# A change to a kernel

A Trainium2 kernel in raw Bass. Each change is traced through the code before it is run; then its result is given, and at the end why.

## The inputs

From the reference program:

~~~python
D_MODEL = 1024
BATCH = 1
SEQ = 1024
DEPTH = 1
DEC_BATCH = 8
DEC_SEQ = 1
PAST_LEN = 2048
PAGE_SIZE = 128
MLA_HEADS = 8
MLA_Q_RANK = 256
MLA_KV_RANK = 128
MLA_NOPE_DIM = 64
MLA_ROPE_DIM = 32
MLA_V_DIM = 64
MLA_LATENT = MLA_KV_RANK + MLA_ROPE_DIM
DIL_PATTERNS = ((128, 1), (512, 4), (2048, 16))
DIL_GROUP_HEADS = 4
DIL_HEADS = DIL_GROUP_HEADS * len(DIL_PATTERNS)
DIL_HEAD_DIM = 64
D_FF = 2816
ROPE_THETA = 10000.0
RMS_EPS = 1e-6
Q_BLOCK = 128
N_BRANCHES = 2
IN_SPLITS = (MLA_Q_RANK, MLA_KV_RANK, MLA_ROPE_DIM,
             DIL_HEADS * DIL_HEAD_DIM, DIL_HEADS * DIL_HEAD_DIM, DIL_HEADS * DIL_HEAD_DIM,
             N_BRANCHES * D_MODEL)
IN_COLS = sum(IN_SPLITS)
kernel_name = "mla_dilated_gated_macaron_step"
~~~

The reference program's inputs, by name, type and shape:

~~~text
x_prompt: float32 [1, 1024, 1024]
x_sample: float32 [8, 1, 1024]
cache_mla: float32 [1, 160, 128, 160]
cache_win0: float32 [1, 8, 128, 2, 4, 64]
cache_win1: float32 [1, 8, 512, 2, 4, 64]
cache_win2: float32 [1, 8, 2048, 2, 4, 64]
page_table: int32 [8, 16]
norm_ffn1: float32 [1, 1024]
ffn1_w_gate: float32 [1, 1024, 2816]
ffn1_w_up: float32 [1, 1024, 2816]
ffn1_w_down: float32 [1, 2816, 1024]
norm_mix: float32 [1, 1024]
w_in: float32 [1, 1024, 4768]
b_gate: float32 [1, 2048]
mla_q_norm: float32 [1, 256]
mla_kv_norm: float32 [1, 128]
mla_w_uq: float32 [1, 256, 768]
mla_w_uk: float32 [1, 128, 8, 64]
mla_w_uv: float32 [1, 128, 8, 64]
w_o_mla: float32 [1, 512, 1024]
w_o_dil: float32 [1, 256, 1024]
w_out: float32 [1, 1024, 1024]
norm_ffn2: float32 [1, 1024]
ffn2_w_gate: float32 [1, 1024, 2816]
ffn2_w_up: float32 [1, 1024, 2816]
ffn2_w_down: float32 [1, 2816, 1024]
norm_final: float32 [1024]
~~~

## The kernel

This version passes the check below. Parts that the changes do not touch are left out, as marked.

~~~python
from contextlib import ExitStack
import numpy as np
import concourse.bass as bass
from concourse import mybir
F32 = mybir.dt.float32
F32R = mybir.dt.float32r
BF16 = mybir.dt.bfloat16
U16 = mybir.dt.uint16
I32 = mybir.dt.int32
ALU = mybir.AluOpType
ACT = mybir.ActivationFunctionType
AX = mybir.AxisListType.X
P = 128
# ... lines 14 to 17 left out
TOK = SEQ + NS
# ... lines 19 to 29 left out
HD = 64
STRIDE = [1, 4, 8]
SLOT_HEAD = [0, 2, 1, 3]
MH = 8
# ... lines 34 to 36 left out
DSCALE = float(HD ** -0.5)
# ... lines 38 to 67 left out
def build(nc, io):
    with ExitStack() as ctx:
# ... lines 70 to 87 left out
        st_rden = sb("st_rden", [P, 8])
# ... lines 89 to 142 left out
        probs = [at(61568, "probs0", [P, 1024]), at(74304, "probs1", [P, 1024])]
        om_hi = at(82560, "om_hi", [P, 4, TOK], F32R)
        om_lo = at(99072, "om_lo", [P, 4, TOK], F32R)
# ... lines 146 to 153 left out
        wukT = at(74496, "wukT", [64, MH * P])
        wuv = at(78592, "wuv", [P, MH * 64])
# ... lines 156 to 169 left out
        u_d = at(73984, "u_d", [NS * GH, 3, NG * HD])
        n_d = at(76288, "n_d", [NS * GH, 16])
        qk_n = at(76352, "qk_n", [NS * GH, NG * HD])
# ... lines 173 to 194 left out
        ps = ctx.enter_context(nc.psum_tensor("ps", [P, 8, 512], F32))
# ... lines 196 to 254 left out
        pT_ready = sem("pT_ready")
        pT_even = sem("pT_even")
        pT_odd = sem("pT_odd")
        pv_ready = sem("pv_ready")
        rden_done = sem("rden_done")
        p_scaled = sem("p_scaled")
        om_hi_done = sem("om_hi_done")
        om_done = sem("om_done")
        dec_landed = sem("dec_landed")
# ... lines 264 to 342 left out
        def prev_tile(g, n):
            return (g == 0 and n > 0) or (g == 1 and n % 2 == 1)
        def n_act_read(c, t):
            if c < 2:
                return 2 * t + c + 1
            return 3 * (c if c < 3 else c - 1) + t + 1
        def n_dve_read(c, t):
            return 3 * (c - 4) + t + 1
        N_VST = [4 + 2 * NG, 4]
        def n_rope_add(e):
            return 4 * (e // 3) + e % 3 + 1 + (e % 3 == 2)
        STEPS = [(h, n) for n in range(8) for h in range(2)]
        PT_GROUPS = []
        for s, (h, n) in enumerate(STEPS):
            for a in range(0, n + 1, 4):
                PT_GROUPS.append((s, a, min(4, n + 1 - a)))
# ... lines 359 to 364 stand in the diff
        def pj_dve_count(j):
            return 9 * (j // 10) + (8 if j % 10 == 8 else min(j % 10 + 1, 9))
        def pT_done(k):
            last = GROUP_OF[4 * (k % 4) + 3][-1] + 1
            return 12 * (k // 4) + (last + 1) // 2, 12 * (k // 4) + last // 2
        def filler(S):
            i, s = divmod(S, 16)
            j = None
# ... lines 373 to 382 stand in the diff
            _, k, kbs = filler(S)
            return k if k is not None and kbs[-1] == 2 * (k % 4) + 1 else None
        def latent_slot(b):
            return (b + NS // 2) % NS
        GSTEPS = [(g, n) for g in range(NG) for n in range(8)]
        V_SLOT = [U_V % RING, (U_V + 1) % RING, (U_V + 2) % RING, (U_V + 3) % RING]
        def by_sequence(z):
            return z.rearrange("p (b x) -> p b x", x=136)[:, :, 0:MH].rearrange("p b h -> p h b")
        DD_N, DD_T, DD_X, DD_P, DD_LAST = 8, 9, 10, 11, 12
        DD_PARTS = {DD_LAST: range(0, 3), DD_LAST + 2: range(3, 6), DD_LAST + 4: range(6, NS)}
        DD_S = [ps[0:32, 6, 256:384], ps[0:32, 6, 384:512], ps[0:32, 7, 256:384]]
        win_in = [io["cache_win0"], io["cache_win1"], io["cache_win2"]]
        win_out = [io["win0_out"], io["win1_out"], io["win2_out"]]
        block = ctx.enter_context(nc.Block())
        @block.sync
        def _(sp):
            def load_unit(n, s):
                sp.dma_start(raw[:, s], io["wstream"][bass.ds(n, 1)].rearrange("a p c -> p (a c)")
# ... lines 401 to 405 left out
            def load_x(t, chunks=slice(0, KD), landed=None):
                sp.dma_start(x[:, chunks, tile(t)], io["xT"].rearrange("m p t -> p m t")[:, chunks, tile(t)]
# ... lines 408 to 410 left out
            sp.dma_start(ones[:], io["ones"]).then_inc(norm_const_landed, 16)
            sp.dma_start(gains[:], io["gains"]).then_inc(norm_const_landed, 16)
# ... lines 413 to 416 left out
            for dst, src in ((ident, "ident"), (identb.bitcast(U16), "identb"), (masks.bitcast(U16), "masks"),
                             (rope_m, "rope_m"), (rope_c, "rope_c"), (rope_s, "rope_s"), (seq_mask, "seq_mask"),
                             (pages, "pages")):
                sp.dma_start(dst[:], io[src]).then_inc(const_landed, 16)
# ... lines 421 to 423 left out
            for part in ((0, N2A), (N2A, N2)):
# ... lines 425 to 429 left out
                if part[0] == 0:
                    sp.wait_ge(down_evac, 2 + 24 * NPAIR)
                    sp.dma_start(io["x_mid"], x[:].rearrange("p m t -> p (m t)")).then_inc(x_kept, 16)
# ... lines 433 to 437 left out
            sp.wait_ge(rope_add, 4 * 12)
            sp.wait_ge(v_ready, 9)
            sp.dma_start(pw_raw[:], io["pairw"][0]).then_inc(pw_landed, 16)
            sp.wait_ge(proj_ready, 96)
            for p in range(4):
                if p < 3:
                    sp.wait_ge(pw_split, p + 1)
                    sp.dma_start(pw_raw[:], io["pairw"][p + 1]).then_inc(pw_landed, 16)
                if p == 2:
                    sp.wait_ge(pj_ready, 40)
                with sp.Fori(0, NPG) as j:
                    for k in range(2):
                        page = sp.value_load(pages[0:1, bass.ds(2 * j + (2 * NPG * p + k), 1)], min_val=0,
                                             max_val=io["cache_mla"].shape[1] - 1)
                        sp.dma_start(latn[:, bass.ds(2 * j + (NPG * latent_slot(2 * p) + k), 1), :],
# ... lines 453 to 460 stand in the diff
                s = STRIDE[g]
                sp.dma_start(v_g[g % 2][:].rearrange("p (r b) c -> p r b c", r=s),
                             io["v_nat"][:, g * 256:(g + 1) * 256].rearrange("(b p r) c -> p r b c", p=P, r=s)
                             ).then_inc(g_landed[g % 2], 16)
            for s in range(3):
                sp.wait_ge(stored[s], 16 * 4)
            for s in range(2):
                sp.wait_ge(v_stored[s], 16 * N_VST[s])
            load_group(0)
            sp.wait_ge(snat_stored, 16 * 10)
            sp.wait_ge(latn_read, NS)
            for b in range(NS):
                sp.dma_start(q_b[:, b], io["q_nat"][b:b + 1].to_broadcast([P, NG * 256])).then_inc(kvd_landed[b], 16)
                for g, (w, d) in enumerate(GROUPS):
                    sp.dma_start(kv_d[:, g, b], win_in[g][b].rearrange("(i d) k h e -> d i (k h e)", d=d)[0]
                                 ).then_inc(kvd_landed[b], 16)
                if b == 1:
                    sp.wait_ge(om_done, OM_ALL)
                    for k, name in enumerate(("q_rows", "k_rows", "v_rows")):
                        sp.dma_start(u_d[:, k], io[name]).then_inc(qd_landed, 16)
                    load_group(1)
            def load_records(g):
                for k in range(NREC):
                    sp.wait_ge(rec_stored[k], 16 * (3 if g == 2 else 2))
                sp.dma_start(recs[:, g], io["rec"][g].rearrange("(n p) c -> p n c", p=P)).then_inc(recs_landed, 16)
            for s, (g, n) in enumerate(GSTEPS):
# ... lines 487 to 493 left out
                sp.dma_start(io["rec"][g][group_tile(g, n)], rec[:, s % NREC]).then_inc(rec_stored[s % NREC], 16)
# ... lines 495 to 497 left out
                if s == DD_LAST + 8:
                    for m in range(EARLY):
                        sp.dma_start(gate_a[m][:], io["gates"][m]).then_inc(ga_landed, 16)
# ... lines 501 to 509 left out
            for m in range(KD):
                for t in range(NT):
# ... lines 512 to 514 left out
                    sp.dma_start(sgt[:, j % 2, :, 0:TILES[t][1]],
                                 io["gates"].rearrange("(a m) p t -> m p a t", a=2)[m][:, :, tile(t)]
# ... lines 517 to 523 left out
                sp.dma_start(x[:, m], io["x_mid"][:, m * TOK:(m + 1) * TOK]).then_inc(x_back, 16)
# ... lines 525 to 540 left out
            for t in range(NT):
                sp.wait_ge(xn_done, 3 * 24 + KD * (t + 1))
                sp.dma_start(io["yT"].rearrange("m p t -> p m t")[:, :, tile(t)], x[:, :, tile(t)]
# ... lines 544 to 548 left out
        def _(pool):
# ... lines 550 to 614 left out
            for b in range(NS):
# ... lines 616 to 618 left out
                nc.gpsimd.tensor_tensor(qk_d[:, b % 2], kv_d[:, :, b, 0:256],
                                        q_b[:, b].rearrange("p (g c) -> p g c", g=NG), ALU.mult).then_inc(dd_pool, 1)
# ... lines 621 to 626 left out
        def _(pe):
            mm = nc.tensor.matmul
            def mm3(out, wh, wl, xh, xl, start, stop):
                a = mm(out, wh, xh, start=start, stop=False)
                mm(out, wh, xl, start=False, stop=False)
                return a, mm(out, wl, xh, start=False, stop=stop)
            def norm(q, t):
# ... lines 634 to 636 left out
                mm(ps[:, t, 0:TILES[t][1]], ones[:], acc[:, tile(t)], start=True, stop=True).then_inc(ss_ready, 1)
# ... lines 638 to 721 left out
            def mm3_tokens(out, k, cols, wh, wl, start, stop):
                a = mm(out, u_hi[:, k, cols], wh, start=start, stop=False)
                mm(out, u_lo[:, k, cols], wh, start=False, stop=False)
                return a, mm(out, u_hi[:, k, cols], wl, start=False, stop=stop)
            for i in range(9):
                cols = slice(i * P, i * P + P) if i < 8 else slice(TOK - P, TOK)
                out01, out2 = ps[:, 6 + i % 2, :], ps[:, 4 + i % 2, 0:256]
                def both(k0, k1):
                    for k in range(k0, k1):
# ... lines 731 to 733 left out
                        a, b = mm3_tokens(out01, k, cols, w_hi[:, V_SLOT[k // 2], part], w_lo[:, V_SLOT[k // 2], part],
# ... lines 735 to 737 left out
                def third():
                    if i == 0:
                        pe.wait_ge(split_done, U_V + 5)
                    for k in range(KD):
                        part = slice((k % 4) * 256, (k % 4) * 256 + 256)
                        a, b = mm3_tokens(out2, k, cols, wv_hi[:, k // 4, part], wv_lo[:, k // 4, part],
# ... lines 744 to 751 left out
                if i == 0:
# ... lines 753 to 755 left out
                    for k in range(6, KD):
                        part = slice((k % 2) * 512, (k % 2) * 512 + 512)
                        _, last = mm3_tokens(out01, k, cols, w_hi[:, V_SLOT[3], part], w_lo[:, V_SLOT[3], part],
# ... lines 759 to 763 left out
                if i == 3:
                    pe.wait_ge(small_sq, 3)
                    for t in range(NT):
                        mm(ps[:, t, 0:TILES[t][1]], ones[:], stage[:, 0, tile(t)], start=True, stop=False)
                        mm(ps[:, t, 0:TILES[t][1]], ones[:], stage[:, 1, tile(t)], start=False, stop=True
                           ).then_inc(small_ss, 1)
                if i in (3, 5):
                    for t in range(1) if i == 3 else range(1, NT):
                        if t > 0:
                            pe.wait_ge(small_std, t)
                        mm(ps[:, (3, 0, 1)[t], 0:TILES[t][1]], ones[:], stage[:, 2, tile(t)], start=True, stop=True
# ... lines 775 to 792 left out
            def projection(j, bank):
# ... lines 794 to 800 left out
                elif e < 8:
                    h, t = divmod(e - 2, NT)
                    for k in range(2):
                        cols = slice((2 * h + k) * P, (2 * h + k + 1) * P)
                        _, last = mm3(ps[:, bank, 0:TILES[t][1]], pw_hi[:, cols], pw_lo[:, cols],
                                      cq_hi[:, k, tile(t)], cq_lo[:, k, tile(t)], k == 0, k == 1)
                else:
                    for n in range(4):
                        out = ps[:, bank, n * P:(n + 1) * P]
                        cols = slice((4 * (e - 8) + n) * P, (4 * (e - 8) + n + 1) * P)
                        mm(out, ckv_hi[:, cols], pw_hi[:, 640:768], start=True, stop=False)
                        mm(out, ckv_lo[:, cols], pw_hi[:, 640:768], start=False, stop=False)
                        last = mm(out, ckv_hi[:, cols], pw_lo[:, 640:768], start=False, stop=True)
                last.then_inc(pj_ready, 1)
            def scores(S):
                i, s = divmod(S, 16)
                h, n = STEPS[s]
# ... lines 818 to 823 left out
                for a in range(0, n + 1, 4):
# ... lines 825 to 827 left out
                    last = mm(ps[:, bank, 0:w], qT[i % 2][h][:, n * P:(n + 1) * P], kT[i % 2][h][:, a * P:a * P + w],
                              start=True, stop=not diag)
                    if diag:
                        last = mm(ps[:, bank, w - P:w], identb[:], masks[:, P:2 * P], start=False, stop=True)
                last.then_inc(scores_ready, 1)
            def transposes(S):
                i, s = divmod(S, 16)
                pe.wait_ge(p_scaled, S + 1)
                for gr in GROUP_OF[s]:
                    _, a, w = PT_GROUPS[gr]
                    if 24 * i + gr >= 2:
                        pe.wait_ge(pT_odd if gr % 2 else pT_even, 12 * i + gr // 2)
                    for k in range(w):
                        last = nc.tensor.transpose(ps[:, 4 + gr % 2, k * P:(k + 1) * P],
                                                   probs[S % 2][:, (a + k) * P:(a + k + 1) * P], ident[:])
                    last.then_inc(pT_ready, 1)
            def values(k, kbs):
                i, g = divmod(k, 4)
                if kbs[0] == 0:
                    even, odd = pT_done(k)
                    pe.wait_ge(pT_even, even)
# ... lines 849 to 860 stand in the diff
                    last.then_inc(pv_ready, 1)
            for j in range(10):
                if 2 <= j < 8:
                    pe.wait_ge(act_read, A0 + 42 + (j - 2) + 1)
                if j == 8:
                    pe.wait_ge(pj_act, pj_act_count(1))
                    pe.wait_ge(pj_dve, pj_dve_count(1))
                projection(j, 6 + j if j < 2 else j - 2)
            scores(0)
            for S in range(N_MLA):
                if S < N_MLA - 1:
                    scores(S + 1)
                j, k, kbs = filler(S)
                if j is not None:
                    pe.wait_ge(pj_act, pj_act_count(j - 1))
                    pe.wait_ge(pj_dve, pj_dve_count(j - 1))
# ... lines 877 to 883 stand in the diff
                b, k = divmod(u, 4)
                if k == 0 and b % 2 == 0:
                    pe.wait_ge(latn_landed[b // 2], 16 * 2 * NPG)
                if k == 0:
                    pe.wait_ge(kr_packed, b + 1)
                if u >= 2:
                    pe.wait_ge(lt_lo_done, 2 * (u - 1))
                for j in range(4):
                    page = 4 * k + j
                    nc.tensor.transpose(ps[:, 4 + u % 2, j * P:(j + 1) * P], latn[:, latent_slot(b) * NPG + page, 0:P], ident[:])
                    last = nc.tensor.transpose(ps[0:96, 6 + u % 2, j * P:(j + 1) * P], kr_nat[:, b % 2, page], ident[:])
                last.then_inc(lt_ready, 1)
            pe.wait_ge(om_done, OM_MLA)
            latents_T(0)
            latents_T(1)
            pe.wait_ge(dec_landed, 32)
            pe.wait_ge(qs_kept, 10)
            for h in range(MH):
                last = mm(ps[:, 0, h * NS:(h + 1) * NS], wukT[:, h * P:(h + 1) * P], qs_all[0:64, h],
# ... lines 903 to 906 left out
            for u in range(4 * NS):
# ... lines 908 to 913 left out
                mm(out, z_hi[:, z], lt_hi[:, u % 4], start=b == 0, stop=False)
                mm(out, z_lo[:, z], lt_hi[:, u % 4], start=False, stop=False)
                mm(out, z_hi[:, z], lt_lo[:, u % 4], start=False, stop=False)
                mm(out, z_rope[:, z], krm[:, u % 4], start=False, stop=b == NS - 1).then_inc(lat_read, 1)
            mm(ps[0:64, 4, 0:NS], qabs[:].rearrange("p b h -> p (b h)"), ckv_s[:], start=True, stop=False)
            dm.by(mm(ps[0:64, 4, 0:NS], q_rope[:].rearrange("p b h -> p (b h)"), kr_s[:], start=False, stop=True))
# ... lines 920 to 928 left out
            for b in range(NS):
                out = ps[0:MH, b // 4, (b % 4) * P:(b % 4 + 1) * P]
                heads = slice(b * MH, (b + 1) * MH)
                mm(out, s_newT[:, heads], ckv_nat[:], start=True, stop=False)
                for j in range(NPG):
                    last = mm(out, dprobsT[:, j, heads], latn[:, latent_slot(b) * NPG + j, 0:P], start=False, stop=j == NPG - 1)
# ... lines 935 to 941 left out
            for h in range(MH):
                last = mm(ps[(h % 2) * 64:(h % 2) * 64 + 64, 3 + h % 2, (h // 2) * NS:(h // 2 + 1) * NS],
                          wuv[:, h * 64:(h + 1) * 64], olat[:, :, h], start=True, stop=True)
            dm.by(last)
            dd = Tally(dd_pe)
            def dsampled(s):
# ... lines 948 to 958 left out
                if s in DD_PARTS:
# ... lines 960 to 962 left out
                    for h in range(2):
                        for g in range(NG):
                            mm(ps[64 * h:64 * h + 64, 7, 384 + first:384 + end], u_d[:, 2, g * HD:(g + 1) * HD],
                               diag_d[:, g, first:end], start=g == 0, stop=False, skip_group_check=True)
                    for b in DD_PARTS[s]:
                        for c in range(2):
                            r = b * GH + 2 * c
                            for g in range(NG):
                                last = mm(ps[:, 7, 384 + r:386 + r], kv_d[:, g, b, 256 + c * P:256 + (c + 1) * P],
# ... lines 972 to 974 left out
            def gscores(s):
# ... lines 976 to 984 left out
                for j in (0, 2, 1, 3):
# ... lines 986 to 988 left out
                    mm(out, q_g[g % 2][rows, h // 2, n * P:(n + 1) * P], k_g[g % 2][rows, h // 2, k0:k0 + w],
                       start=j % 2 == 0, stop=False, skip_group_check=True)
                for half in range(2):
                    out = ps[:, 2 * (s % 2) + half, :].rearrange("p (j c) -> p j c", j=2)[:, :, 0:w]
                    last = mm(out, identb[:], mask.unsqueeze(1).to_broadcast([P, 2, w]), start=False, stop=True,
# ... lines 994 to 1008 left out
            def gvalues(s):
# ... lines 1010 to 1017 left out
                for j in range(GH):
                    h = SLOT_HEAD[j]
                    for k in range(2 if two else 1):
                        kt = n - 1 + k if two else n
                        last = mm(ps[:, 6 + s % 2, j * HD:(j + 1) * HD],
                                  gprobsT[:, s % 2, 256 * j + k * P:256 * j + k * P + P],
                                  v_g[g % 2][:, kt, h * HD:(h + 1) * HD], start=k == 0, stop=k == (1 if two else 0))
                last.then_inc(go_ready, 1)
            pe.wait_ge(om_done, OM_ALL)
# ... lines 1027 to 1035 left out
            def merge_mla(bank, m, t, release):
                s = (U_MIX + m) % RING
                for k in range(4):
                    a, b = mm3(ps[:, bank, 0:TILES[t][1]], w_hi[:, s, k * P:(k + 1) * P],
                               w_lo[:, s, k * P:(k + 1) * P], om_hi[:, k, tile(t)], om_lo[:, k, tile(t)],
# ... lines 1041 to 1105 left out
        def _(act):
# ... lines 1107 to 1114 left out
            def root(q, t):
# ... lines 1116 to 1118 left out
                A(rstd[:, tile(t)], ps[:, t, 0:TILES[t][1]], ACT.Sqrt, bias=eps[:], scale=1.0 / D
                  ).then_inc(std_done, 1)
            def upper(q, t, m):
                if q < 3:
                    e = KD * t + m
                    act.wait_ge(xn_done, 24 * q + e + 1)
                    A(u_hi[:, m, tile(t)], xn[:, e % 3, 0:TILES[t][1]], ACT.Copy).then_inc(u_hi_done, 1)
# ... lines 1126 to 1167 left out
            def hidden(f, c, par, p):
                for t in range(NT):
# ... lines 1170 to 1178 left out
                    A(h_hi[:, par, c, tile(t)], h32[:, b, 0:w], ACT.Copy).then_inc(h_hi_done, 1)
# ... lines 1180 to 1190 left out
            def store_roped(c):
                g, w = divmod(c - 4, 4)
                act.wait_ge(rope_add, 4 * (c - 4) + 4)
                dst = io["q_T"] if w < 2 else io["k_T"]
                act.dma_start(dst[g, w % 2], stage[:, (c - 4) % 3, 0:SEQ]).then_inc(stored[(c - 4) % 3], 16)
            for t in range(NT):
                for c in range(2):
                    act.wait_ge(proj_ready, 2 * t + c + 1)
                    A(cq[:, c, tile(t)], ps[:, 3 * c + t, 0:TILES[t][1]], ACT.Copy).then_inc(act_read, 1)
            for c in range(2, N_CHUNK):
                if c == 3:
                    continue
                for t in range(NT):
# ... lines 1204 to 1206 left out
                    if c == 2:
                        A(ckv[:, tile(t)], ps[:, bank, 0:w], ACT.Copy).then_inc(act_read, 1)
                    else:
# ... lines 1210 to 1214 left out
                        for q in range(4):
                            a, b = 32 * q, 32 * (q ^ 1)
                            last = A(swapped[a:a + 32, e % 2, 0:w], ps[b:b + 32, bank, 0:w], ACT.Copy)
# ... lines 1218 to 1221 left out
            def store_v(i):
                act.wait_ge(v_evac, i + 1)
                if i < 8:
                    act.dma_start(io["v_nat"][i * P:(i + 1) * P], v_stage[:, i % 2]).then_inc(v_stored[i % 2], 16)
                    return
                for g in range(NG):
                    src = v_stage[120:128, i % 2, g * 256:(g + 1) * 256]
                    act.dma_start(io["v_rows"].rearrange("(b h) (g e) -> b g h e", h=GH, g=NG)[:, g],
# ... lines 1230 to 1240 left out
            for k in range(2):
                for t in range(NT):
# ... lines 1243 to 1247 left out
                    A(dst, ps[:, bank, 0:TILES[t][1]], ACT.Sqrt, bias=eps[:], scale=1.0 / (256 if k == 0 else P)
# ... lines 1249 to 1252 left out
            act.dma_start(io["ckv_T"], ckv[:]).then_inc(lat_stored, 16)
            act.dma_start(io["kr_T"], kr[64:96, :]).then_inc(lat_stored, 16)
            act.wait_ge(snat_evac, 3)
            nat = samp_nat[:].rearrange("b (g w) p -> b g (w p)", g=NG)
            act.dma_start(io["q_nat"].rearrange("b (g c) -> b g c", g=NG), nat[:, :, 0:256]).then_inc(snat_stored, 16)
            for g in range(NG):
                act.dma_start(win_out[g][:, GROUPS[g][0] - 1, 0].rearrange("b h e -> b (h e)"), nat[:, g, 256:512]
                              ).then_inc(snat_stored, 16)
                for name, c in (("q_rows", 0), ("k_rows", 256)):
                    act.dma_start(io[name].rearrange("(b h) (g e) -> b g h e", h=GH, g=NG)[:, g],
                                  nat[:, g, c:c + 256].rearrange("b (h e) -> b h e", h=GH)).then_inc(snat_stored, 16)
            act.wait_ge(x_kept, 16)
            for k in range(2):
                A(cq_hi[:, k], cq[:, k], ACT.Copy).then_inc(c_hi_done, 1)
            A(ckv_hi[:], ckv[:], ACT.Copy).then_inc(c_hi_done, 1)
            act.wait_ge(c_ready, 2)
            def rope_rows(par, h, r):
                A(kT[par][h][r:r + 32], kr[64:96, 0:SEQ], ACT.Copy).then_inc(kT_rope, 1)
# ... lines 1271 to 1273 left out
            A(ckv_s[:], ckv[:, SEQ:TOK], ACT.Copy).then_inc(kT_rope, 1)
            A(kr_s[:], kr[64:96, SEQ:TOK], ACT.Copy).then_inc(kT_rope, 1)
            P0 = 3 * N_CHUNK
            A0 = n_act_read(15, 2)
            for i in range(4):
                for k in range(4):
                    slot = 1 + k % 2
                    act.wait_ge(stored[slot], 32 * i + (64 + 16 * (k // 2)))
                    A(bias_col[:, k % 2:k % 2 + 1], gains[:, G_BIAS + 4 * i + k:G_BIAS + 4 * i + k + 1], ACT.Copy
# ... lines 1283 to 1290 left out
                    act.dma_start(io["gates"][4 * i + k],
                                  stage[:, slot]).then_inc(stored[slot], 16)
            def projected(j):
# ... lines 1294 to 1296 left out
                bank = (7 if i > 0 else 6 + e if e < 2 else 6 if e == 8 else e - 2)
                act.wait_ge(pj_ready, j + 1)
                if e < 2:
                    A(kT[i % 2][0][0:64, 512 * e:512 * e + 512], ps[0:64, bank, :], ACT.Copy).then_inc(pj_act, 1)
                elif e < 8:
                    h, t = divmod(e - 2, NT)
                    A(qT[i % 2][h][0:64, tile(t)], ps[0:64, bank, 0:TILES[t][1]], ACT.Copy).then_inc(pj_act, 1)
                else:
                    A(v_pair[i % 2][:, 0:4], ps[:, bank, :].rearrange("p (n e) -> p n e", n=4), ACT.Copy
                      ).then_inc(pj_act, 1)
            def exponential(S):
                h, n = STEPS[S % 16]
                w = (n + 1) * P
                act.wait_ge(negmax_done, S + 1)
                if S >= 2:
                    act.wait_ge(pT_ready, 24 * ((S - 2) // 16) + GROUP_OF[(S - 2) % 16][-1] + 1)
# ... lines 1313 to 1318 stand in the diff
                k = 4 * i + n // 2
                for gr in GROUP_OF[s]:
                    if gr % 2:
                        _, a, w = PT_GROUPS[gr]
                        act.wait_ge(pT_ready, 24 * i + gr + 1)
                        if k >= 2:
                            act.wait_ge(pv_ready, k - 1)
                        A(probsT[k % 2][:, h, a:a + w, (n % 2) * P:(n % 2) * P + P],
                          ps[:, 5, 0:w * P].rearrange("p (k c) -> p k c", k=w), ACT.Copy).then_inc(pT_odd, 1)
            def keep_om(k):
                i, g = divmod(k, 4)
                if k == 0:
                    act.wait_ge(stored[1], 64 + 16 * 8)
                    act.wait_ge(stored[2], 64 + 16 * 8)
                    act.wait_ge(snat_stored, 160)
# ... lines 1334 to 1350 stand in the diff
                if pv_ends(S) is not None:
# ... lines 1352 to 1358 stand in the diff
            A(z_rope[:], zero[0:96].to_broadcast([96, NS * 136]), ACT.Copy).then_inc(q_zeroed, 1)
            act.wait_ge(qs_kept, 10)
            act.wait_ge(q_zeroed, 3)
            for k in range(3):
                da.by(A(by_sequence(z_rope[32 * k:32 * k + 32]), qs_all[64:96], ACT.Copy))
            da.by(A(q_rope[:].rearrange("p b h -> p h b"), qs_all[64:96], ACT.Copy))
            for u in range(4 * NS):
                act.wait_ge(lt_ready, u + 1)
                if u >= 4:
                    act.wait_ge(lat_read, u - 3)
                A(lt_hi[:, u % 4], ps[:, 4 + u % 2, :], ACT.Copy).then_inc(lt_hi_done, 1)
                A(krm[:, u % 4], ps[0:96, 6 + u % 2, :], ACT.Copy).then_inc(lt_hi_done, 1)
            act.wait_ge(dm_v, 9)
            da.by(A(dprobs[:], ps[0:64, 0:4, :].rearrange("p a c -> p (a c)"), ACT.Exp,
                    bias=s_stat[:, 3:4], scale=MSCALE, accum_out=s_stat[:, 4:5]))
            da.by(A(s_stat[:, 5:6], s_stat[:, 0:1], ACT.Exp, bias=s_stat[:, 3:4], scale=MSCALE))
            act.wait_ge(dm_pe, 3)
            for k in range(2):
                da.by(A(dprobsT[:, 8 * k:8 * k + 8], ps[:, 5 + k, :], ACT.Copy))
            act.wait_ge(dm_pe, 6)
            da.by(A(om_hi[0:64, :, SEQ:TOK], ps[0:64, 3, 0:32].rearrange("p (k b) -> p k b", k=4), ACT.Copy))
            da.by(A(om_hi[64:128, :, SEQ:TOK], ps[64:128, 4, 0:32].rearrange("p (k b) -> p k b", k=4), ACT.Copy))
            dda = Tally(dd_act)
            def dsampled(s):
                if s == DD_X:
                    act.wait_ge(dd_v, N_DDX)
                    for g in range(NG):
                        dda.by(A(p_d[:, g], DD_S[g], ACT.Exp, bias=n_d[:, 5:6], scale=DSCALE,
                                 accum_out=n_d[:, 6 + g:7 + g]))
                    dda.by(A(n_d[:, 10:13], n_d[:, 0:3], ACT.Exp, bias=n_d[:, 5:6], scale=DSCALE,
                             accum_out=n_d[:, 9:10]))
            def gcopy_odd(s):
# ... lines 1391 to 1393 left out
                A(gprobsT[:, s % 2, 512:1024].rearrange("p (j c) -> p j c", j=2)[:, :, 0:w],
                  ps[:, 5, :].rearrange("p (j c) -> p j c", j=2)[:, :, 0:w], ACT.Copy).then_inc(gT_odd, 1)
            act.wait_ge(om_done, OM_ALL)
            for s in range(24):
# ... lines 1398 to 1401 left out
                for j in range(GH):
                    last = A(gprobs[:, s % 2, 256 * j:256 * j + w],
                             ps[:, 2 * (s % 2) + j // 2, 256 * (j % 2):256 * (j % 2) + w], ACT.Exp,
                             bias=rec[:, s % NREC, 256 + j:257 + j], scale=DSCALE,
# ... lines 1406 to 1412 left out
            for k in range(4):
                half, c = divmod(k, 2)
                act.wait_ge(oa_ready, k + 1)
                A(od_hi[:, c, half * 512:half * 512 + 512], ps[:, 2 * c + half, :], ACT.Copy).then_inc(od_hi_done, 1)
            A(od_hi[:, :, SEQ:TOK], osd[:], ACT.Copy).then_inc(od_hi_done, 1)
            for j in range(NT * KD):
                m, t = divmod(j, NT)
                act.wait_ge(merged, j + 1)
                A(m_hi[:, m, tile(t)], m32[:, j % 3, 0:TILES[t][1]], ACT.Copy).then_inc(m_hi_done, 1)
# ... lines 1422 to 1425 left out
        def _(dve):
# ... lines 1427 to 1430 left out
            def normalize(q, t, m):
# ... lines 1432 to 1439 left out
                V.scalar_tensor_tensor(dst, x[:, m, tile(t)], gains[:, G_NORM[q] + m:G_NORM[q] + m + 1],
                                       rstd[:, tile(t)], ALU.mult, ALU.mult).then_inc(xn_done, 1)
# ... lines 1442 to 1468 left out
            def hidden(f, c, par, between=None):
                for t in range(NT):
# ... lines 1471 to 1476 left out
                    V.tensor_tensor(h32[:, b, 0:w], ps[:, 3 + t, 0:w], silu[:, b, 0:w], ALU.mult).then_inc(h_mul, 1)
# ... lines 1478 to 1482 left out
            def add_down_block(p, j, m, t):
                dve.wait_ge(down_ready, 24 * p + (j + 2))
                V.scalar_tensor_tensor(x[:, m, tile(t)], ps[:, 6 + j % 2, 0:TILES[t][1]], 0.5, x[:, m, tile(t)],
                                       ALU.mult, ALU.add).then_inc(down_evac, 1)
# ... lines 1487 to 1504 left out
            for c in range(3, N_CHUNK):
                for t in range(NT):
# ... lines 1507 to 1509 left out
                    if c == 3:
# ... lines 1511 to 1513 left out
                        kt.by(V.tensor_tensor(rot[r, t % 2, 0:w], ps[0:32, bank, 0:w], rope_m[0:32, tile(t)], ALU.mult))
                        n = kt.by(V.tensor_tensor(swapped[r, t % 2, 0:w], ps[32:64, bank, 0:w], rope_m[32:64, tile(t)],
                                                  ALU.mult))
# ... lines 1517 to 1525 left out
                    V.tensor_tensor(rot[:, e % 2, 0:w], ps[:, bank, 0:w], rope_c[:, tile(t)], ALU.mult
                                    ).then_inc(dve_read, 1)
                    V.tensor_tensor(swapped[:, e % 2, 0:w], swapped[:, e % 2, 0:w], rope_s[:, tile(t)], ALU.mult
# ... lines 1529 to 1552 left out
            for k in range(2):
                r = rq[:] if k == 0 else stage[:, 0]
                for t in range(NT):
# ... lines 1556 to 1558 left out
                    for c in range(2 if k == 0 else 1):
                        z = cq[:, c, tile(t)] if k == 0 else ckv[:, tile(t)]
                        col = (G_Q if k == 0 else G_KV) + c
                        st.by(V.scalar_tensor_tensor(z, z, gains[:, col:col + 1], r[:, tile(t)], ALU.mult, ALU.mult))
# ... lines 1563 to 1574 left out
            def projected(j):
# ... lines 1576 to 1582 left out
                elif e < 8:
                    h, t = divmod(e - 2, NT)
                    V.tensor_tensor(qT[i % 2][h][64:128, tile(t)], ps[64:128, bank, 0:TILES[t][1]],
                                    rope_m[64:128, tile(t)], ALU.mult).then_inc(pj_dve, 1)
                    if t == NT - 1:
                        dve.wait_ge(pj_act, pj_act_count(j))
                        dve.wait_ge(pj_dve, pj_dve_count(j))
                        V.tensor_copy(qs_all[:, 2 * i + h], qT[i % 2][h][:, SEQ:TOK]).then_inc(qs_kept, 1)
                else:
                    V.tensor_copy(v_pair[i % 2][:, 4:8], ps[:, bank, :].rearrange("p (n e) -> p n e", n=4)
                                  ).then_inc(pj_dve, 1)
            def row_max(S):
                h, n = STEPS[S % 16]
                w = (n + 1) * P
                dve.wait_ge(scores_ready, S + 1)
                V.tensor_reduce(st_max[:, S % 8:S % 8 + 1],
                                ps[:, 2 * (S % 2):2 * (S % 2) + 2, :].rearrange("p a c -> p (a c)")[:, 0:w],
                                axis=AX, op=ALU.max).then_inc(max_done, 1)
# ... lines 1601 to 1614 stand in the diff
                k = 4 * i + n // 2
                for gr in GROUP_OF[s]:
                    if gr % 2 == 0:
                        _, a, w = PT_GROUPS[gr]
                        dve.wait_ge(pT_ready, 24 * i + gr + 1)
                        if k >= 2:
                            dve.wait_ge(pv_ready, k - 1)
                        V.tensor_copy(probsT[k % 2][:, h, a:a + w, (n % 2) * P:(n % 2) * P + P],
                                      ps[:, 4, 0:w * P].rearrange("p (k c) -> p k c", k=w)).then_inc(pT_even, 1)
            def om_lower(k):
# ... lines 1625 to 1647 stand in the diff
            for z in (z_hi, z_lo):
                V.tensor_tensor(z[:], zero[:].to_broadcast([P, NS * 136]), zero[:].to_broadcast([P, NS * 136]),
                                ALU.add).then_inc(q_zeroed, 1)
            V.tensor_copy(samp[64:96, 0:MH], qs_all[96:128]).then_inc(qs_kept, 1)
            dve.wait_ge(qs_kept, 9)
            V.tensor_tensor(qs_all[64:96], qs_all[64:96], samp[64:96, 0:MH], ALU.add).then_inc(qs_kept, 1)
            dve.wait_ge(dm_pe, 1)
            dve.wait_ge(q_zeroed, 3)
            q = ps[:, 0, 0:64].rearrange("p (h b) -> p h b", h=MH)
            n = dv.by(V.tensor_copy(by_sequence(z_hi[:]), q))
            dv.by(V.tensor_copy(qabs[:].rearrange("p b h -> p h b"), q))
            dve.wait_ge(dm_v, n)
            dv.by(V.tensor_tensor(by_sequence(z_lo[:]), q, by_sequence(z_hi[:]).bitcast(F32), ALU.subtract))
            dve.wait_ge(dm_act, 3)
            zr = by_sequence(z_rope[64:96])
            dv.by(V.tensor_tensor(zr, qs_all[64:96], zr.bitcast(F32), ALU.subtract))
# ... lines 1664 to 1672 left out
            dv.by(V.tensor_tensor(s_tmp[:], ps[0:64, 4, 0:NS], seq_mask[:], ALU.mult))
# ... lines 1674 to 1681 left out
            dv.by(V.tensor_scalar(s_stat[:, 3:4], s_stat[:, 2:3], -MSCALE, None, ALU.mult))
# ... lines 1683 to 1687 left out
            dv.by(V.tensor_scalar(s_new[:], seq_mask[:], s_stat[:, 5:6], s_stat[:, 7:8], ALU.mult, ALU.mult))
            dv.by(V.tensor_scalar(dprobs[:], dprobs[:], s_stat[:, 7:8], None, ALU.mult))
# ... lines 1690 to 1696 left out
            for k in range(2):
                dve.wait_ge(dm_act, 9 + k)
                r = slice(64 * k, 64 * k + 64)
                V.tensor_tensor(om_lo[r, :, SEQ:TOK], ps[r, 3 + k, 0:32].rearrange("p (k b) -> p k b", k=4),
                                om_hi[r, :, SEQ:TOK].bitcast(F32), ALU.subtract).then_inc(om_done, 1)
            d = Tally(dd_v)
            def dsampled(s):
# ... lines 1704 to 1707 left out
                if s == DD_N:
                    dve.wait_ge(qd_landed, 16 * 3)
                    n = d.by(V.tensor_tensor(qk_n[:], u_d[:, 0], u_d[:, 1], ALU.mult))
# ... lines 1711 to 1714 left out
                if s == DD_X - 1:
# ... lines 1716 to 1721 left out
                    n = d.by(V.tensor_scalar(n_d[:, 5:6], n_d[:, 13:14], -DSCALE, None, ALU.mult))
                    assert n == N_DDX, n
                if s == DD_P - 1:
# ... lines 1725 to 1729 left out
                    n = d.by(V.tensor_scalar(n_d[:, 0:3], n_d[:, 10:13], n_d[:, 15:16], None, ALU.mult))
                    dve.wait_ge(dd_v, n)
                    for g in range(NG):
                        d.by(V.tensor_scalar(diag_d[:, g], ident[0:32, 0:32], n_d[:, g:g + 1], None, ALU.mult))
                    n = d.by(V.tensor_scalar(p_d[:], p_d[:], n_d[:, 15:16], None, ALU.mult))
# ... lines 1735 to 1746 left out
            def gmax(s):
# ... lines 1748 to 1756 left out
                V.tensor_scalar(rec[:, s % NREC, 256:260], st_max[:, 4 * (s % 2):4 * (s % 2) + 4], -DSCALE, None, ALU.mult
# ... lines 1758 to 1776 left out
            def early(j):
# ... lines 1778 to 1782 left out
                V.tensor_tensor(m_part[:, m, tile(t)], ps[:, 4 + j % 4, 0:w], gate_a[m][:, tile(t)], ALU.mult
# ... lines 1784 to 1797 left out
            for g in range(NG):
                n = c.by(V.tensor_tensor(recs[:, g, :, 260:264], recs[:, g, :, 260:264], wgt[:, g], ALU.mult))
# ... lines 1800 to 1806 left out
            for g in range(NG):
                n = c.by(V.tensor_tensor(wgt[:, g], wgt[:, g], dsum[:, 0], ALU.mult))
# ... lines 1809 to 1811 left out
            for half in range(2):
                part = slice(4 * half, 4 * half + 4)
                for g in range(NG):
                    n = c.by(V.tensor_tensor(comb[:, min(g, 1), part].rearrange("p n (j e) -> p n j e", j=GH),
                                             recs[:, g, part, 0:256].rearrange("p n (j e) -> p n j e", j=GH),
                                             wgt[:, g, part].unsqueeze(3).to_broadcast([P, 4, GH, HD]), ALU.mult))
# ... lines 1818 to 1824 left out
            for k in range(4):
                half, c = divmod(k, 2)
                dve.wait_ge(od_hi_done, k + 1)
                cols = slice(half * 512, half * 512 + 512)
                V.tensor_tensor(od_lo[:, c, cols], ps[:, 2 * c + half, :], od_hi[:, c, cols].bitcast(F32), ALU.subtract
# ... lines 1830 to 1838 left out
            for j in range(NT * KD):
# ... lines 1840 to 1848 left out
                if m >= EARLY:
                    V.tensor_tensor(m32[:, j % 3, 0:w], ps[:, bank, 0:w], sgt[:, j % 2, 0, 0:w], ALU.mult
                                    ).then_inc(g_mulA, 1)
                V.tensor_tensor(gated[:, 0:w], ps[:, bank + 1, 0:w], sgt[:, j % 2, 1, 0:w], ALU.mult
# ... lines 1853 to 1875 left out
def weight_stream(w):
    def down_cols(a, cols):
        k = a.shape[0] // P
        return a[:, cols].reshape(k, P, -1).transpose(1, 0, 2).reshape(P, -1)
# ... lines 1880 to 1903 left out
    for g in range(NG):
        for c0 in (c_q, c_k):
            for c in range(2):
                units.append(down_cols(w_in, slice(c0 + g * 256 + c * P, c0 + g * 256 + c * P + P)))
# ... lines 1908 to 1912 left out
    w_dil = w["w_o_dil"][0].reshape(GH, HD, D)[SLOT_HEAD].reshape(GH * HD, D)
    for m in range(KD):
        cols = slice(m * P, m * P + P)
        units.append(np.concatenate([down_cols(w["w_o_mla"][0], cols), down_cols(w_dil, cols),
# ... lines 1917 to 1932 left out
def tables():
# ... lines 1934 to 1939 left out
    c, s = angles(HD)
# ... lines 1941 to 1953 left out
SCRATCH = {
    "q_T": (NG, 2, P, SEQ), "gates": (16, P, TOK), "x_mid": (P, KD * TOK), "rec": (NG, SEQ, 264), "q_nat": (NS, NG * 256),
    "q_rows": (NS * GH, NG * HD), "k_rows": (NS * GH, NG * HD), "v_rows": (NS * GH, NG * HD),
}
OUTPUTS = {
    "yT": (KD, P, TOK), "k_T": (NG, 2, P, SEQ), "v_nat": (SEQ, NG * 256), "ckv_T": (P, TOK), "kr_T": (32, TOK),
    "win0_out": (NS, 128, 2, GH, HD), "win1_out": (NS, 512, 2, GH, HD), "win2_out": (NS, 2048, 2, GH, HD),
}
def kernel(**inputs):
# ... lines 1963 to 1966 left out
    def cols(v):
        return v.reshape(-1, P).T
    arrays = {
# ... lines 1970 to 1972 left out
        "gains": np.concatenate([cols(w[k]) for k in ("norm_ffn1", "norm_mix", "norm_ffn2", "norm_final",
                                                      "mla_q_norm", "mla_kv_norm", "b_gate")], axis=1),
        "wukT": w["mla_w_uk"][0].transpose(2, 1, 0).reshape(64, MH * P),
        "wuv": w["mla_w_uv"][0].reshape(P, MH * 64),
# ... lines 1977 to 1983 left out
    io = {}
    for name, a in arrays.items():
        io[name] = nc.dram_tensor(f"in_{name}", a.shape, mybir.dt.from_np(a.dtype), kind="ExternalInput").ap()
    for name, shape in SCRATCH.items():
        io[name] = nc.dram_tensor(f"scratch_{name}", shape, F32, kind="Internal").ap()
    for name, shape in OUTPUTS.items():
        io[name] = nc.dram_tensor(f"out_{name}", shape, F32, kind="ExternalOutput").ap()
    build(nc, io)
# ... lines 1992 to 1996 left out
    for g, (win, _) in enumerate(GROUPS):
# ... lines 1998 to 2001 left out
        kv = np.stack([k[SEQ - keep:].reshape(keep, GH, HD), v[SEQ - keep:].reshape(keep, GH, HD)], axis=1)
# ... lines 2003 to 2006 left out
~~~

## The check

Each version is built for the chip and then run in the instruction-level simulator with its race detector on. The run must end, and the outputs must be finite and agree with the reference within bounds. A version can fail by a data race, a semaphore race, a deadlock, NaN or inf, wrong values, a read of memory that it has not written, or a refusal by the build. The simulator fills memory that was never written with NaN and refuses most reads of bytes that still belong to an earlier tile. The race detector takes semaphore waits and drains, with what follows from them, as order. Queue order serves between TensorE's matmuls and transposes, except in the row-tile case below; on another engine it does not order a compute instruction's write after an earlier compute instruction's read, whatever the distance. It also counts as data races, when nothing orders them, two engines on one PSUM bank and 32-partition quadrant, reads included; two matmuls from different row tiles of one tiling mode into one bank and quadrant; and two Pool instructions in which different Q7 cores both read or both write the same 16 partitions, the cores being counted from each operand's start partition. A wait on an engine's compute instruction covers its earlier compute instructions. Most reads of SBUF or PSUM bytes last written under another tensor's name are refused, padding included.

## Change 1, to the kernel above

~~~diff
--- before.py
+++ after.py
@@ -359,6 +359,7 @@
         GROUP_OF = [[g for g, gr in enumerate(PT_GROUPS) if gr[0] == s] for s in range(16)]
         assert len(PT_GROUPS) == 24
         N_MLA = 64
+        OM_BANK = [6] * 15 + [7]
         OM_MLA, OM_ALL = 16, 18
         def pj_act_count(j):
             return 9 * (j // 10) + min(j % 10 + 1, 9)
@@ -373,10 +374,11 @@
             first = 4 if i == 0 else 0
             if i < 3 and first <= s < first + 10:
                 j = 10 * (i + 1) + s - first
-            pv = {5: (4 * i, (0, 1)), 9: (4 * i + 1, (0, 1)), 10: (4 * i + 1, (2, 3)), 13: (4 * i + 2, (0, 1)),
-                  14: (4 * i + 2, (2, 3)), 15: (4 * i + 2, (4, 5))}
+            pv = {6: (4 * i, (0, 1)), 10: (4 * i + 1, (0, 1)), 11: (4 * i + 1, (2, 3)), 14: (4 * i + 2, (0, 1)),
+                  15: (4 * i + 2, (2, 3))}
             if i > 0:
-                pv.update({1: (4 * i - 1, (0, 1, 2)), 2: (4 * i - 1, (3, 4, 5)), 3: (4 * i - 1, (6, 7))})
+                pv.update({0: (4 * i - 2, (4, 5)), 2: (4 * i - 1, (0, 1, 2)), 3: (4 * i - 1, (3, 4, 5)),
+                           4: (4 * i - 1, (6, 7))})
             k, kbs = pv.get(s, (None, ()))
             return j, k, kbs
         def pv_ends(S):
@@ -453,8 +455,6 @@
                                      io["cache_mla"][0, bass.ds(page, 1)].rearrange("a p c -> p a c")
                                      ).then_inc(latn_landed[p], 16)
             sp.wait_ge(om_done, OM_MLA)
-            sp.dma_start(wukT[:], io["wukT"]).then_inc(dec_landed, 16)
-            sp.dma_start(wuv[:], io["wuv"]).then_inc(dec_landed, 16)
             def load_group(g):
                 sp.dma_start(q_g[g % 2][:], io["q_T"][g].rearrange("c p t -> p c t")).then_inc(g_landed[g % 2], 16)
                 sp.dma_start(k_g[g % 2][:], io["k_T"][g].rearrange("c p t -> p c t")).then_inc(g_landed[g % 2], 16)
@@ -849,12 +849,12 @@
                     pe.wait_ge(pT_odd, odd)
                     pe.wait_ge(pj_act, pj_act_count(10 * i + 9))
                     pe.wait_ge(pj_dve, pj_dve_count(10 * i + 9))
-                    if k >= 2:
-                        pe.wait_ge(om_done, k - 1)
+                    if 1 <= k < 15:
+                        pe.wait_ge(om_done, k)
                 for kb in kbs:
                     c0 = P if kb == 2 * g + 1 else 0
                     for h in range(2):
-                        last = mm(ps[h * HD:(h + 1) * HD, 6, (k % 2) * 256 + c0:(k % 2) * 256 + 256],
+                        last = mm(ps[h * HD:(h + 1) * HD, OM_BANK[k], c0:256],
                                   v_pair[i % 2][:, kb, h * HD:(h + 1) * HD], probsT[k % 2][:, h, kb, c0:256],
                                   start=kb == 0, stop=kb == 2 * g + 1, skip_group_check=True)
                 if kbs[-1] == 2 * g + 1:
@@ -877,7 +877,10 @@
                     projection(j, 7)
                 if k is not None:
                     values(k, kbs)
-                transposes(S)
+                if S > 0:
+                    transposes(S - 1)
+            values(14, (4, 5))
+            transposes(N_MLA - 1)
             values(15, range(8))
             dm = Tally(dm_pe)
             def latents_T(u):
@@ -1313,6 +1316,12 @@
                 A(probs[S % 2][:, 0:w], ps[:, 2 * (S % 2):2 * (S % 2) + 2, :].rearrange("p a c -> p (a c)")[:, 0:w],
                   ACT.Exp, bias=st_negm[:, S % 8:S % 8 + 1], scale=MSCALE,
                   accum_out=st_den[:, S % 8:S % 8 + 1]).then_inc(probs_done, 1)
+            def scale(S):
+                h, n = STEPS[S % 16]
+                w = (n + 1) * P
+                act.wait_ge(rden_done, S + 1)
+                A(probs[S % 2][:, 0:w], probs[S % 2][:, 0:w], ACT.Copy, scale=st_rden[:, S % 8:S % 8 + 1]
+                  ).then_inc(p_scaled, 1)
             def copy_odd(S):
                 i, s = divmod(S, 16)
                 h, n = STEPS[s]
@@ -1334,17 +1343,18 @@
                     for s in range(2):
                         act.wait_ge(v_stored[s], 16 * N_VST[s])
                 act.wait_ge(pv_ready, k + 1)
-                A(om_hi[:, i, g * 256:(g + 1) * 256], ps[:, 6, (k % 2) * 256:(k % 2) * 256 + 256], ACT.Copy
+                A(om_hi[:, i, g * 256:(g + 1) * 256], ps[:, OM_BANK[k], 0:256], ACT.Copy
                   ).then_inc(om_hi_done, 1)
             for j in range(9):
                 projected(j)
             act.wait_ge(lat_stored, 32)
             exponential(0)
             for S in range(N_MLA):
+                if S < N_MLA - 1:
+                    exponential(S + 1)
+                scale(S)
                 if S > 0:
                     copy_odd(S - 1)
-                if S < N_MLA - 1:
-                    exponential(S + 1)
                 j, _, _ = filler(S)
                 if j is not None:
                     projected(j)
@@ -1352,7 +1362,11 @@
                     keep_om(pv_ends(S))
                 if S < 4:
                     rope_rows(1, S // 2, 64 + 32 * (S % 2))
+            keep_om(14)
             copy_odd(N_MLA - 1)
+            act.wait_ge(pT_ready, 24 * 4)
+            act.dma_start(wukT[:], io["wukT"]).then_inc(dec_landed, 16)
+            act.dma_start(wuv[:], io["wuv"]).then_inc(dec_landed, 16)
             keep_om(15)
             da = Tally(dm_act)
             act.wait_ge(om_done, OM_MLA)
@@ -1601,14 +1615,9 @@
                 dve.wait_ge(max_done, S + 1)
                 V.tensor_scalar(st_negm[:, S % 8:S % 8 + 1], st_max[:, S % 8:S % 8 + 1], -MSCALE, None, ALU.mult
                                 ).then_inc(negmax_done, 1)
-            def scale(S):
-                h, n = STEPS[S % 16]
-                w = (n + 1) * P
+            def reciprocal_sum(S):
                 dve.wait_ge(probs_done, S + 1)
                 V.reciprocal(st_rden[:, S % 8:S % 8 + 1], st_den[:, S % 8:S % 8 + 1]).then_inc(rden_done, 1)
-                dve.wait_ge(rden_done, S + 1)
-                V.tensor_scalar(probs[S % 2][:, 0:w], probs[S % 2][:, 0:w], st_rden[:, S % 8:S % 8 + 1], None, ALU.mult
-                                ).then_inc(p_scaled, 1)
             def copy_even(S):
                 i, s = divmod(S, 16)
                 h, n = STEPS[s]
@@ -1625,23 +1634,24 @@
                 i, g = divmod(k, 4)
                 cols = slice(g * 256, (g + 1) * 256)
                 dve.wait_ge(om_hi_done, k + 1)
-                V.tensor_tensor(om_lo[:, i, cols], ps[:, 6, (k % 2) * 256:(k % 2) * 256 + 256],
+                V.tensor_tensor(om_lo[:, i, cols], ps[:, OM_BANK[k], 0:256],
                                 om_hi[:, i, cols].bitcast(F32), ALU.subtract).then_inc(om_done, 1)
             for j in range(10):
                 projected(j)
                 if j == 7:
                     row_max(0)
             for S in range(N_MLA):
+                if S < N_MLA - 1:
+                    row_max(S + 1)
+                reciprocal_sum(S)
                 if S > 0:
                     copy_even(S - 1)
-                scale(S)
-                if S < N_MLA - 1:
-                    row_max(S + 1)
                 j, _, _ = filler(S)
                 if j is not None:
                     projected(j)
                 if pv_ends(S) is not None:
                     om_lower(pv_ends(S))
+            om_lower(14)
             copy_even(N_MLA - 1)
             om_lower(15)
             dv = Tally(dm_v)
~~~

### Trace

1. The hunks in order.
- `OM_BANK = [6]*15 + [7]`: PSUM banks 6 and 7.
- `filler`: each `pv` entry moves one step later; `(4i+2,(4,5))` moves to s=0 of the next i.
- SP: the `wukT`/`wuv` loads are removed; `sp.wait_ge(om_done, OM_MLA)` stays.
- `values`: waits `om_done >= k` for 1≤k<15; output goes to `ps[.., OM_BANK[k], c0:256]`.
- PE loop: `transposes(S-1)`; tail is `values(14,(4,5))`, `transposes(63)`, `values(15)`.
- ACT: new `scale(S)` on `probs`, `st_rden`, `rden_done`, `p_scaled`.
- `keep_om` reads `OM_BANK[k]`, columns 0:256.
- ACT loop: exp(S+1), scale(S), copy_odd(S-1).
- ACT tail: `keep_om(14)`; the two loads follow `pT_ready >= 96`.
- DVE: `scale` becomes `reciprocal_sum`.
- `om_lower` reads the new bank; the loop is row_max(S+1), reciprocal_sum(S), copy_even(S-1); `om_lower(14)` is added.

2. Groups. Steps s=0..7 (n≤3) have one group each, gr=0..7. Steps s=8..15 have two each: s=8 has 8,9 and s=15 has 22,23. The total is 24 per i, so `pT_ready` ends at 96, matching `24 * 4`.

3. Queue order in trip S.
- PE: scores(S+1), projection, values, transposes(S-1).
- ACT: exp(S+1), scale(S), copy_odd(S-1), projected, keep_om.
- DVE: row_max(S+1), recip(S), copy_even(S-1), projected, om_lower.

4. Do the `probs` waits form a cycle? exp(S+1) waits `pT_ready` for step S-1, produced at the end of PE trip S. transposes(S-1) waits `p_scaled >= S`, from scale(S-1) in ACT trip S-1, before exp(S+1). scale(S) waits `rden_done >= S+1`; recip(S) waits `probs_done >= S+1`, from exp(S) in ACT trip S-1. Ahead of it row_max(S+1) waits scores(S+1), the first item of PE trip S. Every producer lies earlier in these chains.

5. Data order on `probs`. exp(S), then `probs_done`, recip, `rden_done`, scale(S): the same-engine read-after-write is closed by `act.wait_ge(rden_done, S + 1)`. exp(S+2) overwrites the buffer after the `pT_ready` wait for step S, whose transposes waited `p_scaled >= S+1`. recip(S+8) rewrites the `st_rden` column after exp(S+8), which waited for transposes(S+6), hence scale(S+6), and that covers scale(S). The operand is a [128,1] fp32 SBUF pointer scale with `ACT.Copy`. The Trainium skill, "ScalarE: Activation LUTs", gives scale as an immediate or a per-partition pointer, so the form is legal.

6. Transposes against copies. Group gr waits for the copy of group gr-2: `12*i + gr//2`. For steps with one group, gr-2 belongs to step S-3; for two groups, to step S-2, copied in trip S-1 of ACT or DVE. Both precede PE's trip S need. Bank 4 is read only by DVE and bank 5 only by ACT, each after `pT_ready`.

7. Can `values` wait on a copy that sits behind exp(S+1)? `pT_done(k)` covers step 4g+3.
- k=4i starts at s=6 and needs step 3, transposed in PE trip 4, copied in trip 4.
- k=4i+1 at s=10 needs step 7; k=4i+2 at s=14 needs step 11; k=4i-1 at s=2 needs step 15 of i-1, transposed and copied in trip s=0.
- In each case the copy is two trips back. ACT trip S-2 needs only PE trips up to S-2.

Conversely, copies for k wait `pv_ready >= k-1`, the end of values(k-2). The first step of k is 4g, copied in trip 4g+1.
- g=0: trip 1 needs 4i-2, ending at s=0.
- g=1: trip 5 needs 4i-1, ending at s=4.
- g=2: trip 9 needs 4i, ending at s=6.
- g=3: trip 13 needs 4i+1, ending at s=11.
All four end in an earlier PE trip.

8. Bank 6 with a single slot. values(k) waits `om_done >= k`, that is om_lower(k-1), which waited `om_hi_done`, so both readers are finished. End and next start: 6→10, 11→14, 0→2, 4→6. om_lower(k-1) in DVE trip S needs keep_om in ACT trip S, behind exp(S+1) and PE trip S; the next start is at least two trips later. `pv_ends` gives k in order: S=16 ends k=2 (kbs[-1]=5=2·2+1), S=20 ends k=3 (7). At i=3 the loop ends k=10..13, and the tail supplies 14 and 15, so `om_done` reaches 16 = `OM_MLA`. `start=kb == 0` for h=0 and h=1 touches different quadrants, and no other `start` hits bank 6 while a group is open: projections use bank 7 and transposes banks 4 and 5.

9. Projection against the moved values. values(4i) waits `pj_act_count(10i+9)` and `pj_dve_count(10i+9)`; those projections ran in the previous i, at s up to 13 (i=0) or 9. A projection at trip S waits for projected(j-1) from trip S-1 or earlier, which needs only PE trips up to S-1. Is `v_pair[(i+1)%2]` overwritten early? Its last reader, values(4i-1), ends at s=4. The overwrite comes at e=8, s=8 for i≥1, after `pj_ready` from a later PE instruction, which covers the earlier matmuls. The DVE wait in `projected` and lines 794–800 are left out.

10. Bank 7 for k=15. Its last readers are projected(38) on ACT and projected(39) on DVE. values(15) waits `pj_act_count(39)`=36 and `pj_dve_count(39)`=36, which closes them. values(15) has no `om_done` wait, but writes bank 7 while keep_om(14) and om_lower(14) read bank 6. `pT_done(15)` gives last=24, so (48,48). copy_odd(63) follows keep_om(14), which needs `pv_ready >= 15` from values(14,(4,5)), issued before transposes(63). That tail call has kbs[0]=4, so it waits on nothing. latents_T writes banks 4–7 after `pe.wait_ge(om_done, OM_MLA)`.

11. Score banks. scores(S+1) overwrites banks 2·((S+1)%2), last read by row_max(S-1) and exp(S-1). Before the change, transposes(S-1) preceded it. Now transposes(S-2) does, in trip S-1, with `p_scaled >= S-1`, which proves scale(S-2). In the new ACT order exp(S-1) comes before scale(S-2) in trip S-2, so that wait covers it; exp(S-1) waited `negmax_done`, covering row_max(S-1). For S=1, scores(2) overwrites bank 0 with no transpose before it, since trip 0 has none and filler(0) is empty. exp(0) reads that bank. The waits of `scores`, lines 818–823, are left out, so this place is open on the printed lines. Similarly scores(2) only; scores(3) follows transposes(0), covering exp(1).

12. The moved loads. `wukT` at 74496 spans 4096 bytes to 78592; `wuv` spans 2048 bytes to 80640. `probs1` at 74304 spans 4096 bytes to 78400, so `wukT` overlaps it. The last users are scale(63) and transposes(63); `act.wait_ge(pT_ready, 24 * 4)` covers both. Which tensors lie in 78400–80640 is left out. If `probsT`, `v_pair` or a DVE-written buffer lay there, values(15) would still be reading it; `qT`/`kT` readers on PE precede transposes(63) and are covered. `dec_landed` still totals 32, and `pe.wait_ge(dec_landed, 32)` guards the readers.

13. Weighing. The printed waits give no cycle, the counts 96, 48 and 16 agree, and banks 6 and 7 are closed. Two places turn on unprinted lines: scores(2) against exp(0), and the tenants under `wuv`. The riskiest printed new access is the `wukT` load over `probs1`, closed by `act.wait_ge(pT_ready, 24 * 4)`. The forecast is a pass, with a data race the likeliest alternative.

Verdict before the run: it passes the check (chance of passing: 66 in 100).

### Result

The version passed the check. It also gave the right result on a Trainium2 chip.

## Why change 1 passed

A near version failed with a data race:

~~~text
PsumBankConflict: PSUM bank conflict (core 0): PE WRITE(ps) and the earlier Activation READ(ps) both use PSUM bank 6, partitions 0-31, and nothing orders them: the earlier instruction is Activation instruction #709 and engine PE is only synchronized with Activation instructions through #708.
Prior Instruction I-19907 : ACT Activation wait:S[pv_ready]>=11 out=[dt.float32r@om_hi_97_set+2576:[[4128, 128], [1, 256]]] in=[dt.float32@ps_set+3072:[[4096, 128], [1, 256]], 0, 1, 0] func=ActivationFunctionType.Copy  update:S[om_hi_done]++1
[cut]
~~~

From that version to this one:

~~~diff
--- before.py
+++ after.py
@@ -360,4 +360,5 @@
         assert len(PT_GROUPS) == 24
         N_MLA = 64
+        OM_BANK = [6] * 15 + [7]
         OM_MLA, OM_ALL = 16, 18
         def pj_act_count(j):
@@ -849,10 +850,10 @@
                     pe.wait_ge(pj_act, pj_act_count(10 * i + 9))
                     pe.wait_ge(pj_dve, pj_dve_count(10 * i + 9))
-                    if k >= 2:
-                        pe.wait_ge(om_done, k - 1)
+                    if 1 <= k < 15:
+                        pe.wait_ge(om_done, k)
                 for kb in kbs:
                     c0 = P if kb == 2 * g + 1 else 0
                     for h in range(2):
-                        last = mm(ps[h * HD:(h + 1) * HD, 6, (k % 2) * 256 + c0:(k % 2) * 256 + 256],
+                        last = mm(ps[h * HD:(h + 1) * HD, OM_BANK[k], c0:256],
                                   v_pair[i % 2][:, kb, h * HD:(h + 1) * HD], probsT[k % 2][:, h, kb, c0:256],
                                   start=kb == 0, stop=kb == 2 * g + 1, skip_group_check=True)
@@ -1343,5 +1344,5 @@
                         act.wait_ge(v_stored[s], 16 * N_VST[s])
                 act.wait_ge(pv_ready, k + 1)
-                A(om_hi[:, i, g * 256:(g + 1) * 256], ps[:, 6, (k % 2) * 256:(k % 2) * 256 + 256], ACT.Copy
+                A(om_hi[:, i, g * 256:(g + 1) * 256], ps[:, OM_BANK[k], 0:256], ACT.Copy
                   ).then_inc(om_hi_done, 1)
             for j in range(9):
@@ -1634,5 +1635,5 @@
                 cols = slice(g * 256, (g + 1) * 256)
                 dve.wait_ge(om_hi_done, k + 1)
-                V.tensor_tensor(om_lo[:, i, cols], ps[:, 6, (k % 2) * 256:(k % 2) * 256 + 256],
+                V.tensor_tensor(om_lo[:, i, cols], ps[:, OM_BANK[k], 0:256],
                                 om_hi[:, i, cols].bitcast(F32), ALU.subtract).then_inc(om_done, 1)
             for j in range(10):
~~~

The weak place is PSUM bank 6 between `values(k)` and the two readers of group k-1. The Trainium skill, "PSUM — Partial Sum Buffer", states that two engines on one bank and quadrant collide even at different columns, and the message applies that rule.

The near version kept the column halves and `pe.wait_ge(om_done, k - 1)`. Its prior instruction is `keep_om(10)`: `pv_ready >= 11`, and `om_hi` offset 2576 = 2·1032 + 512. The message is cut before the PE write, but the printed code fixes it: `values(11)` is the next write to bank 6, and `values(12)` already waits `om_done >= 11`, which covers `keep_om(10)`. `values(11)` waited only for `om_done >= 10`, that is `om_lower(9)`.

In the kernel before the change, `keep_om(10)` ran in trip 47 and `copy_odd(47)` in trip 48, so the `pT_odd` wait of `values(11)` covered it; `pT_even` covered `om_lower(10)` likewise. The new `filler` ends k=10 at S=48, so `keep_om(10)` follows `copy_odd(47)`, likely #709 after #708. For k=2 and k=6 the `pj_act` and `pj_dve` waits before `projection(j, 7)` still give cover; at i=3 no projection runs.

`pe.wait_ge(om_done, k)` closes this: `om_lower(k-1)` waits `om_hi_done >= k`, so both readers have finished. k=15 skips that wait because `OM_BANK[15]` is 7, whose last readers are covered by `pj_act_count(39)` and `pj_dve_count(39)`, both 36.

The trace in hindsight. Step 8 decided it, with step 10 for bank 7. Step 6 holds two false statements, neither fatal. "For steps with one group, gr-2 belongs to step S-3" fails at s=0 for i≥1, where it is group 22 of step S-2; at s=8, groups 6 and 7 belong to S-3 and S-2. "Bank 4 is read only by DVE and bank 5 only by ACT" fails for `projected(6)` and `projected(7)`, where both engines read them. Steps 9, 11 and 12 rested on left-out lines. The pass under the race detector settles the two open doubts: `scores(2)` against `exponential(0)`, and the tenants under `wuv`.

To carry over. When a change shifts matmul groups or copies by a trip, recount for each PSUM bank which wait orders the next TensorE write after the previous group's ScalarE and VectorE reads; separate column halves of one bank and quadrant give no protection. Check the last outer trip by itself, where cover from other work's waits is absent.
